# A change to a kernel

A Trainium2 kernel in Tile. Each change is traced through the code before it is run; then its result is given, and at the end why.

## The inputs

From the reference program:

~~~python
D_MODEL = 1024
BATCH = 1
SEQ = 512
DEPTH = 1
D_MIX = D_MODEL
D_SSM = D_MIX // 2
D_FNO = D_MIX - D_SSM
SSM_GROUP = 16
N_SSM_GROUPS = D_SSM // SSM_GROUP
SSM_STATE = 64
N_FOURIER_GROUPS = 4
FOURIER_GROUP = D_FNO // N_FOURIER_GROUPS
DT_MIN = 1e-3
DT_MAX = 1e-1
PEER_HEADS = 8
PEER_NKEYS = 128
PEER_EXPERTS = PEER_NKEYS * PEER_NKEYS
PEER_TOPK = 16
PEER_QDIM = 256
PEER_HALF = PEER_QDIM // 2
PEER_BLOCK = 128
RMS_EPS = 1e-6
kernel_name = "hybrid_s5_fnet_peer_encoder_block"
~~~

The reference program's inputs, by name, type and shape:

~~~text
x: float32 [1, 512, 1024]
norm1_g: float32 [1, 1024]
w_in: float32 [1, 1024, 1024]
ssm_a_re: float32 [1, 2, 32, 64]
ssm_a_im: float32 [1, 2, 32, 64]
ssm_log_step: float32 [1, 2, 32]
ssm_b_re: float32 [1, 2, 32, 64, 16]
ssm_b_im: float32 [1, 2, 32, 64, 16]
ssm_c_re: float32 [1, 2, 32, 16, 64]
ssm_c_im: float32 [1, 2, 32, 16, 64]
ssm_d: float32 [1, 32, 16]
w_glu: float32 [1, 512, 512]
w_fourier: float32 [1, 4, 128, 128]
w_out: float32 [1, 1024, 1024]
norm2_g: float32 [1, 1024]
w_query: float32 [1, 1024, 2048]
sub_keys: float32 [1, 8, 2, 128, 128]
expert_u: float32 [1, 16384, 1024]
expert_v: float32 [1, 16384, 1024]
final_g: float32 [1024]
~~~

## The kernel

This version passes the check below. Parts that the changes do not touch are left out, as marked.

~~~python
import math
from contextlib import ExitStack
import numpy as np
import concourse.bass as bass
import concourse.tile as tile
from concourse import mybir
from concourse.masks import make_identity
FT = mybir.dt.float32
FR = mybir.dt.float32r
I32 = mybir.dt.int32
U32 = mybir.dt.uint32
AF = mybir.ActivationFunctionType
OP = mybir.AluOpType
AX = mybir.AxisListType
S, D = 512, 1024
NT = S // 128
KD = D // 128
NGRP, PST, CG = 32, 64, 16
TC = 8
NCH = S // TC
HEADS, TOPK = 8, 16
# ... lines 22 to 25 left out
TD = NDENSE * 128
JA = 90
IG = 8
# ... lines 29 to 47 left out
POSITIONS = [[n for n, (a, b) in enumerate(CANDS) if (a + 1) * (b + 1) <= r1] for _, r1 in RANKS]
C1 = 6.28125
C2 = float(np.float32(2 * math.pi - C1))
C3 = float(np.float32(2 * math.pi - C1 - float(np.float32(2 * math.pi - C1))))
PI_LO = 3.1415925
def bc(ap, shape):
    return ap.to_broadcast(shape)
def build(ctx, tc, A, dbg=None, stop=None):
    nc = tc.nc
    ve, se, ge, te = nc.vector, nc.scalar, nc.gpsimd, nc.tensor
    consts = ctx.enter_context(tc.tile_pool(name="consts", bufs=1))
    keep = ctx.enter_context(tc.tile_pool(name="keep", bufs=1))
    blk = ctx.enter_context(tc.tile_pool(name="blk", bufs=2))
# ... lines 61 to 63 left out
    dram = ctx.enter_context(tc.tile_pool(name="dram", bufs=1, space=bass.MemoryType.DRAM))
# ... lines 65 to 68 left out
    def acc_stage(bufs, fixed=None):
        accs.close()
        acc_pool[:] = accs.enter_context(tc.tile_pool(name="pacc", bufs=bufs, space=bass.MemoryType.PSUM)), bufs
        if fixed:
            return accs.enter_context(tc.tile_pool(name=fixed, bufs=1, space=bass.MemoryType.PSUM)).tile([128, 512], FT, name=fixed)
    def mm_bank():
        return bank("mm", 2)
    def misc_bank():
        return bank("misc", 2)
    def mm3(ps, ah, al, bh, bl, first, last):
        te.matmul(ps, lhsT=ah, rhs=bh, start=first, stop=False)
        te.matmul(ps, lhsT=ah, rhs=bl, start=False, stop=False)
        te.matmul(ps, lhsT=al, rhs=bh, start=False, stop=last)
    pace = [None]
    def split(raw, shape, hi, lo, eng=None):
        se.activation(hi, raw, AF.Copy)
        ins = (eng or ve).tensor_tensor(lo, raw, hi.bitcast(FT), OP.subtract)
# ... lines 86 to 89 left out
    ident = consts.tile([128, 128], FT, name="ident")
    make_identity(nc, ident)
    eps = consts.tile([128, 1], FT, name="eps")
    ve.memset(eps, EPS)
    ssd = consts.tile([128, 4], FT, name="ssd")
    nc.sync.dma_start(ssd, A["ssm_d"])
    xv = A["x"].rearrange("(k j) d -> j k d", j=TC)
    ov = A["out"].rearrange("(k j) d -> j k d", j=TC)
    def load_x(pool):
        x = [pool.tile([128, D], FT, name=f"x{i}") for i in range(NT)]
# ... lines 100 to 103 left out
    def rstd_of(ss):
        r = keep.tile([128, 1], FT, tag="rstd", bufs=4, name="rstd")
        se.activation(r, ss, AF.Sqrt, bias=eps, scale=1.0 / D)
        ve.reciprocal(r, r)
        return r
    def sumsq(xt, scr):
        ss = keep.tile([128, 1], FT, tag="ss", bufs=4, name="ss")
        se.activation(scr, xt, AF.Square, accum_out=ss)
        return ss
    def row(pool, name, tag=None, bufs=1):
        t = pool.tile([128, D], FT, name=name, tag=tag or name, bufs=bufs)
        nc.sync.dma_start(t, bass.AP(tensor=A[name].tensor, offset=A[name].offset, ap=[[0, 128], [1, D]]))
        return t
    def normed(xt, out, g, scr=None):
        r = rstd_of(sumsq(xt, out if scr is None else scr))
        ve.scalar_tensor_tensor(out, xt, r, g, op0=OP.mult, op1=OP.mult)
    def turned_parts(t, hi, lo, i, bank=misc_bank):
        cs = slice(i * 128, (i + 1) * 128)
        pss = []
        for k in range(0, KD, 4):
            ps = bank()
            for a in range(4):
                te.transpose(ps[:, a * 128:(a + 1) * 128], t[:, (k + a) * 128:(k + a + 1) * 128], ident)
            pss.append(ps[:, :].rearrange("p (k t) -> p k t", k=4))
        for k, src in zip(range(0, KD, 4), pss):
            se.activation(hi[:, k:k + 4, cs], src, AF.Copy)
            ve.tensor_tensor(lo[:, k:k + 4, cs], src, hi[:, k:k + 4, cs].bitcast(FT), OP.subtract)
    left = ExitStack()
    ygp = left.enter_context(tc.tile_pool(name="ygp", bufs=1))
    fpl = left.enter_context(tc.tile_pool(name="fT", bufs=1))
    s5 = ExitStack()
    sc = s5.enter_context(tc.tile_pool(name="s5c", bufs=1, side="right"))
    sw = s5.enter_context(tc.tile_pool(name="s5w", bufs=1, side="right"))
    pro = ExitStack()
    sp = pro.enter_context(tc.tile_pool(name="pro", bufs=1))
    ctx.enter_context(tc.manual_schedule())
    hs_ = ExitStack()
    hp = hs_.enter_context(tc.tile_pool(name="hT", bufs=1, side="right"))
    hTh = hp.tile([128, KD, S], FR, name="hTh")
    hTl = hp.tile([128, KD, S], FR, name="hTl")
    zpair = [ygp.tile([128, 2, S], FT, tag=f"z{q}", name=f"zc{q}") for q in range(2)]
    zc = [zpair[q // 2][:, q % 2] for q in range(4)]
    yg = zc
    zd = dram.tile([4, TC, 128, NCH], FT, name="zd")
    yd = dram.tile([4, 128, 8, NCH], FT, name="yd")
    kd = dram.tile([8, CG, 4, (2 * TC - 1) * CG], FT, name="kd")
    def load(pool, name, shape, src=None, queue=None):
        t = pool.tile(shape, FT, name=name)
        (queue or nc.sync).dma_start(t, A[name] if src is None else src)
        return t
    def w_raw(c):
        raw = blk.tile([128, 1024], FT, tag="raw", bufs=3, name="raw")
        nc.sync.dma_start(raw.rearrange("p (k c) -> p k c", k=KD),
                          A["w_in"][:, c * 128:(c + 1) * 128].rearrange("(k p) c -> p k c", p=128))
        return raw
    def w_parts(raw, eng=None):
        h, l = (blk.tile([128, 1024], FR, tag=t, bufs=3, name=t) for t in ("whi", "wlo"))
        split(raw, None, h, l, eng)
        return [t.rearrange("p (k c) -> p k c", k=KD) for t in (h, l)]
    def zT(ps, w, ts=slice(0, S)):
        h, l = w
        for k in range(KD):
            mm3(ps[:, ts], h[:, k], l[:, k], hTh[:, k, ts], hTl[:, k, ts], k == 0, k == KD - 1)
    def z_ssm(q, ps):
        se.activation(zc[q], ps, AF.Copy)
        nc.scalar.dma_start(zd[q].rearrange("j r k -> r j k"), zc[q].rearrange("r (j k) -> r j k", j=TC)[:, ::-1])
    def cmul(pool, ore, oim, ar, ai, br, bi, shape, conj_b=False, neg_im=False, eng=None):
        e = eng or ve
        t1, t2 = (pool.tile(shape, FT, tag=f"{'gm' if eng else 'cm'}{c}", name=f"cm{c}") for c in (1, 2))
        e.tensor_tensor(t1, ar, br, OP.mult)
        e.tensor_tensor(ore, ai, bi, OP.mult)
        e.tensor_tensor(ore, t1, ore, OP.add if conj_b else OP.subtract)
        e.tensor_tensor(t2, ai, br, OP.mult)
        e.tensor_tensor(oim, ar, bi, OP.mult)
        if neg_im:
            flat = (lambda t: t.rearrange("p g n c -> p (g n c)")) if len(shape) == 4 else (lambda t: t)
            ve.scalar_tensor_tensor(flat(oim), flat(t2), -1.0, flat(oim), op0=OP.mult, op1=OP.subtract)
        else:
            e.tensor_tensor(oim, t2, oim, OP.subtract if conj_b else OP.add)
    G = NGRP
    warm = consts.tile([128, 1], FT, name="warm")
    se.activation(warm, eps, AF.Exp)
    lam = load(sp, "ssm_lam", [128, 3, G])
    are, aim, lst = (lam[:, c] for c in range(3))
    def load_tile(i):
        xt = sw.tile([128, D], FT, tag="v", bufs=3, name="xt") if i < 3 else sw.tile([128, D], FT, tag="win", name="xt")
        for h in range(2):
            nc.sync.dma_start(xt[h * 64:(h + 1) * 64], xv[2 * i + h])
        return xt
    xt = [load_tile(0)]
    g1 = row(sw, "norm1_g", tag="winT", bufs=2)
    xt.append(load_tile(1))
    raws = [w_raw(0)]
    xt.append(load_tile(2))
    raws.append(w_raw(1))
    xt.append(load_tile(3))
# ... lines 200 to 207 stand in the diff
    ve.tensor_tensor(dre, are, step, OP.mult)
    r1 = sp.tile([128, G], FT, name="r1")
# ... lines 210 to 216 stand in the diff
    for m in range(6):
        ve.tensor_scalar(ang[:, 1 + m], ang[:, 0], float(TC * 2 ** m), None, op0=OP.mult)
    rnd = sp.tile([128, NA, G], FT, name="rnd")
    ve.tensor_scalar(rnd, ang, 1.0 / (2 * math.pi), MAGIC, op0=OP.mult, op1=OP.add)
    ve.tensor_scalar(rnd, rnd, MAGIC, None, op0=OP.subtract)
    for c in (C1, C2, C3):
        ve.scalar_tensor_tensor(ang, rnd, -c, ang, op0=OP.mult, op1=OP.add)
    ve.tensor_scalar(ang, ang, PI_LO, -PI_LO, op0=OP.min, op1=OP.max)
    csn = sp.tile([128, 2, NA, G], FT, name="csn")
# ... lines 226 to 242 stand in the diff
        normed(xt[i], xt[i], g1, sw.tile([128, D], mybir.dt.bfloat16, tag="cm2", name="scr"))
# ... lines 244 to 254 stand in the diff
    ve.tensor_tensor(pw[:, 0, 1], r1, csn[:, 0, 0], OP.mult)
    ve.tensor_tensor(pw[:, 1, 1], r1, csn[:, 1, 0], OP.mult)
    n = 1
    while n < TC:
        shp = [128, n, G]
        cmul(sw, pw[:, 0, n + 1:2 * n + 1], pw[:, 1, n + 1:2 * n + 1], pw[:, 0, 1:n + 1], pw[:, 1, 1:n + 1],
# ... lines 261 to 285 stand in the diff
    cmul(sw, kap[:, 0], kap[:, 1], num, pw[:, 1, 1], are, aim, [128, G], conj_b=True)
    den = sp.tile([128, 2, G], FT, name="den")
    ve.tensor_tensor(den[:, 0], are, are, OP.mult)
    ve.tensor_tensor(den[:, 1], aim, aim, OP.mult)
    ve.tensor_tensor(den[:, 0], den[:, 0], den[:, 1], OP.add)
    ve.reciprocal(den[:, 0], den[:, 0])
    ve.tensor_tensor(kap, kap, bc(den[:, 0:1], [128, 2, G]), OP.mult)
    ck = sc.tile([128, 2, G, CG], FT, name="ck")
    shp = [128, G, CG]
    cmul(sw, ck[:, 0], ck[:, 1], cre, cim, bc(kap[:, 0, :, None], shp), bc(kap[:, 1, :, None], shp), shp)
    pro.close()
    fT = []
    zf = {}
    def z_fourier(g, w, ks):
        if ks.start == 0:
            zf[g] = acc_bank()
        ps = zf[g]
        h, l = w
        for k in ks:
            mm3(ps, h[:, k], l[:, k], hTh[:, k], hTl[:, k], k == 0, k == KD - 1)
        if ks.stop == KD:
            h = fpl.tile([128, S], FR, tag=f"fTh{g}", name="fTh")
            l = fpl.tile([128, S], FR, tag=f"fTl{g}", name="fTl")
            se.activation(h, ps, AF.Copy)
# ... lines 310 to 351 stand in the diff
            ps = mm_bank()
# ... lines 353 to 359 stand in the diff
            se.activation(kb0[:, a2:a2 + 2], pv2[32:48, :, TC * CG:(TC + 1) * CG], AF.Copy)
        ve.tensor_tensor(kf[0:16, :, 0:CG], kf[0:16, :, 0:CG], kb0, OP.add)
        nc.sync.dma_start(kd[n, :, :, 0:(TC - 1) * CG], kf[32:48, :, CG:TC * CG])
        nc.sync.dma_start(kd[n, :, :, (TC - 1) * CG:], kf[0:16, :, 0:TC * CG])
    def toeplitz(n):
        toep = sw.tile([128, GQ, TC * CG], FT, name="toep", bufs=2)
        for g in range(GQ):
            src = kd[n, :, g]
            nc.sync.dma_start(toep[:, g], bass.AP(tensor=src.tensor, offset=src.offset,
# ... lines 369 to 420 stand in the diff
    ends = {}
    def states_load(n, pool=sw, tag="yT"):
        if n % 2:
            yT = ends[n] = pool.tile([128, S], FT, tag=tag, name="yT")
            nc.sync.dma_start(yT.rearrange("r (i k) -> r i k", i=TC), yd[n // 2].rearrange("(i c) g k -> (c g) i k", i=TC))
    def states_end(n):
        if n % 2:
            q, yT = n // 2, ends.pop(n)
            ve.scalar_tensor_tensor(yT, zc[q], ssd[:, q:q + 1], yT, op0=OP.mult, op1=OP.add)
# ... lines 430 to 441 stand in the diff
        fstate["a"] = ash, asl
    traw = {}
    def table_load(i):
        traw[i] = raw = blk.tile([128, 2, 512], FT, tag="raw", bufs=3, name="raw")
        nc.sync.dma_start(raw, A["dft_t"][:, i * 128:(i + 1) * 128].rearrange("c p t -> p c t"))
    def table(i, c):
        h = fp.tile([128, 512], FR, tag=f"tbh{c}", name="tbh")
        l = fp.tile([128, 512], FR, tag=f"tbl{c}", name="tbl")
        split(traw[i][:, c], None, h, l, ge)
        fstate["tab", c] = h, l
    def columns(i):
        ash, asl = fstate["a"]
        pqh = fp.tile([128, 4, 2, 128], FR, tag="pqh", name="pqh")
        pql = fp.tile([128, 4, 2, 128], FR, tag="pql", name="pql")
        for a2 in range(2):
            ps = mm_bank()
            for a in range(2):
                g = 2 * a2 + a
                cs = slice(i * 128, (i + 1) * 128)
                mm3(ps[:, a * 256:(a + 1) * 256], fT[g][0][:, cs], fT[g][1][:, cs],
                    ash[:, g].rearrange("p c d -> p (c d)"), asl[:, g].rearrange("p c d -> p (c d)"), True, True)
            dh, dl = (t[:, 2 * a2:2 * a2 + 2].rearrange("p g c d -> p (g c d)") for t in (pqh, pql))
            se.activation(dh, ps, AF.Copy)
            ve.tensor_tensor(dl, ps, dh.bitcast(FT), OP.subtract)
        fstate["pq"] = pqh, pql
    def rows(i, c):
        (th, tl), (pqh, pql) = fstate["tab", c], fstate["pq"]
        if i + c == 0:
            fstate["acc"] = [acc_bank() for _ in range(4)]
        fac = fstate["acc"]
        for g in range(4):
            mm3(fac[g], pqh[:, g, c], pql[:, g, c], th, tl, i + c == 0, i == NT - 1 and c == 1)
    w.append(w_parts(raws[3]))
# ... lines 475 to 477 left out
    for q in range(2):
        zT(zp[q], w[q], slice(256, 512))
        z_ssm(q, zp[q])
    raws = [w_raw(4), w_raw(5)]
    inputs(0)
    zT(zp[2], w[2])
    w.append(w_parts(raws[0]))
    z_ssm(2, zp[2])
    turned_in(0)
    weights_in(1)
    zT(zp[3], w[3])
    kernels(0)
    toeplitz(0)
    weights_out(1)
    weights_turn(1)
    z_ssm(3, zp[3])
    w = w[4]
    states_in(0)
    wg, yp, mix = [], [], {}
    graw = {}
    def glu_load(k):
        graw[k] = raw = blk.tile([128, 2, 512], FT, tag="raw", bufs=3, name="raw")
        nc.sync.dma_start(raw, A["w_glu"][k * 128:(k + 2) * 128].rearrange("(a p) c -> p a c", a=2))
    def glu_weights(k):
        h = gp.tile([128, 512], FR, name=f"wgh{k}")
        l = gp.tile([128, 512], FR, name=f"wgl{k}")
        split(graw[k // 2 * 2][:, k % 2], None, h, l, ge)
        wg.append((h, l))
    def glu_input(k, eng=None):
        h, l = ((gp.tile([128, S], FR, name=f"yg{p}{k}") if k < 3 else fp.tile([128, S], FR, tag=f"pq{p}", name="yg"))
                for p in "hl")
        split(yg[k], None, h, l, eng)
        yp.append((h, l))
# ... lines 511 to 516 stand in the diff
        if n == 0:
            z_fourier(0, w, range(0, 4))
        turned_in(n + 1)
        scan(n)
        if n:
            states_load(n - 1)
        if n < 2:
            raws.append(w_raw(6 + n))
        if n + 2 < 8:
            weights_in(n + 2)
        if 0 < n < 3:
            z_fourier(n, w, range(0, 4))
        elif n == 3:
            z_fourier(n, w, range(0, KD))
            hs_.close()
            fp = left.enter_context(tc.tile_pool(name="fo", bufs=1))
            gp = left.enter_context(tc.tile_pool(name="glu", bufs=1))
            fourier_weights()
        elif n:
            rows(n - 4, 0)
        kernels(n + 1)
        toeplitz(n + 1)
        if n + 2 < 8:
            weights_out(n + 2)
        if n > 3:
            table(n - 3, 0)
        if n < 3:
            z_fourier(n, w, range(4, 8))
            w = w_parts(raws[n + 1])
        elif n > 3:
            rows(n - 4, 1)
            table(n - 3, 1)
            if n < 6:
                table_load(n - 2)
# ... lines 551 to 565 left out
        if n == 6:
            glu_weights(2)
            glu_weights(3)
            glu_input(0, ge)
            glu_input(1, ge)
            glu_input(2, ge)
        states_in(n + 1)
        states_out(n)
    def wo_raw(k):
        raw = blk.tile([128, 1024], FT, tag="raw", bufs=3, name="raw")
        nc.sync.dma_start(raw, A["w_out"][k * 128:(k + 1) * 128])
        return raw
    def wo_parts(raw, eng, pool=None):
        h, l = ((pool or blk).tile([128, 1024], FR, tag=t, bufs=4 if pool else 3, name=t) for t in ("whi", "wlo"))
        split(raw, None, h, l, eng)
# ... lines 581 to 583 left out
    wo = {k: wo_parts(wr[k], ge) for k in (4, 5)}
    rows(3, 0)
    rows(3, 1)
    fac = fstate["acc"]
    ga = [mm_bank(), mm_bank()]
    def glu(cs, ks):
        for c in cs:
            for k in ks:
                o = slice(c * 128, (c + 1) * 128)
# ... lines 593 to 600 left out
    hnat = hpool.tile([128, D], FT, name="hnat")
    ms = left.enter_context(tc.tile_pool(name="ms", bufs=1))
    ga += [misc_bank(), misc_bank()]
    glu((2, 3), range(3))
    for g in range(4):
        h = fpl.tile([128, S], FR, tag=f"fTh{g}", name="mfh")
        l = fpl.tile([128, S], FR, tag=f"fTl{g}", name="mfl")
        se.activation(h, fac[g], AF.Copy)
        ve.tensor_tensor(l, fac[g], h.bitcast(FT), OP.subtract)
# ... lines 610 to 614 left out
    wo[7] = wo_parts(wr[7], ge, ms)
    wr = {k: wo_raw(k) for k in (0, 1)}
    def wo_part(i, k, first, last):
        cs = slice(i * 128, (i + 1) * 128)
        for f in range(2):
            fs = slice(f * 512, (f + 1) * 512)
            mm3(po[i][f], mix[k][0][:, cs], mix[k][1][:, cs], wo[k][0][:, fs], wo[k][1][:, fs], first, last)
    po = {i: [acc_bank() for _ in range(2)] for i in range(2)}
    states_end(7)
    glu_input(3)
    sg = [fp.tile([128, 2, S], FT, tag=t, name="sg") for t in ("ash", "asl")]
    se.activation(sg[0][:, 0, 0:1], eps, AF.Sigmoid)
    for n, k in enumerate((4, 5, 6, 7)):
# ... lines 628 to 630 left out
    mg = [tuple(fp.tile([128, S], FR, tag=f"tb{p}{c}", name="mg") for p in "hl") for c in range(2)]
    mg2 = [fp.tile([128, 2, S], FR, tag=f"pq{p}", name="mg") for p in "hl"]
    mg += [tuple(t[:, c] for t in mg2) for c in range(2)]
    for c in range(4):
        se.activation(sg[c // 2][:, c % 2], ga[c], AF.Sigmoid)
    wo[0] = wo_parts(wr[0], ge, ms)
    wo[1] = wo_parts(wr[1], ge, ms)
    wr = {k: wo_raw(k) for k in (2, 3)}
    for c in range(4):
        ve.tensor_tensor(sg[c // 2][:, c % 2], sg[c // 2][:, c % 2], yg[c], OP.mult)
        mix[c] = mg[c]
        split(sg[c // 2][:, c % 2], None, *mix[c])
    for i, new in ((2, mm_bank), (3, misc_bank)):
        po[i] = [new() for _ in range(2)]
    for n, k in enumerate((6, 7, 4, 5)):
        for i in range(2, 4):
            wo_part(i, k, n == 0, False)
    wo[2] = wo_parts(wr[2], ge, ms)
# ... lines 649 to 663 left out
    st = {}
# ... lines 665 to 667 left out
    T, V, G = [0.0], [0.0], [0.0]
    def on_ve(us):
        V[0] = max(V[0], T[0]) + us
    def on_ge(us):
        G[0] = max(G[0], T[0]) + us
    start = None
    def block_tile(tag, dt):
        return blk.tile([128, 1024], dt, tag=tag, bufs=3, name=tag)
    def load_gates(g, n):
        if n == 0:
            st["g", g] = vpool.tile([128, TD, IG], FT, tag="gb", bufs=2, name="gb")
        ts = slice(n * TD // 4, (n + 1) * TD // 4)
        nc.sync.dma_start(st["g", g][:, ts], gd[g, :, ts])
    def load(p):
        kind, b = seq[p]
        st["raw", p] = raw = block_tile("raw", FT)
        if kind == "v":
            nc.sync.dma_start(raw, A["expert_v"][b * 128:(b + 1) * 128])
            if b not in FRESH and b not in HELD:
                st["p", b] = pt = vpool.tile([128, TD], FT, tag="pre", bufs=5, name="pre")
                nc.sync.dma_start(pt, pre_d[KEPT.index(b)])
            if b == 0:
                for n in range(4):
                    load_gates(0, n)
            elif 2 <= b % IG <= 5 and b // IG + 1 < 128 // IG:
                load_gates(b // IG + 1, b % IG - 2)
            return
        src = A["w_query"][:, b * 128:(b + 1) * 128].rearrange("(k p) c -> p k c", p=128) if kind == "q" else A["expert_uT"][b]
        nc.sync.dma_start(raw.rearrange("p (k c) -> p k c", k=KD), src)
    def parts(p):
        kind, b = seq[p]
        raw, h, l = st.pop(("raw", p)), block_tile("whi", FR), block_tile("wlo", FR)
        st["hl", p] = h, l
        if kind != "v":
            if max(G[0], T[0]) + LOWP <= T[0] + STEP[seq[max(p - 2, 0)][0]] + STEP[seq[p - 1][0]]:
                split(raw, None, h, l, ge)
                on_ge(LOWP)
                on_ve(HELDUP)
            else:
                split(raw, None, h, l)
# ... lines 708 to 710 left out
        pt, gb = st.pop(("p", b)), st["g", b // IG]
        ah = vpool.tile([128, TD], FR, tag="ah", bufs=3, name="ah")
        al = vpool.tile([128, TD], FR, tag="al", bufs=3, name="al")
        st["a", b] = ah, al
        ve.tensor_tensor(pt, pt, gb[:, :, b % IG], OP.mult)
        split(raw, None, h, l)
        split(pt, None, ah, al)
    def product(p):
        kind, b = seq[p]
        if ("ps", p) in st:
            return
        h, l = st.pop(("hl", p))
        if kind == "v":
            last.append((b, *st.pop(("a", b)), h, l))
            if 128 - LAST <= b < 127:
                return
            for i in range(NDENSE):
                cs = slice(i * 128, (i + 1) * 128)
                for f in range(2):
                    fs = slice(f * 512, (f + 1) * 512)
# ... lines 731 to 736 left out
        st["ps", p] = ps = mm_bank()
        for k in range(KD):
            mm3(ps[:, :n], h[:, k], l[:, k], h2h[:, k, :n], h2l[:, k, :n], k == 0, k == KD - 1)
    def early(ps):
        yield
        for p in ps:
            st["ps", p] = mm_bank()
        for n in range(2):
            ts = slice(n * 256, (n + 1) * 256)
            for p in ps:
                h, l = (t.rearrange("p (k c) -> p k c", k=KD) for t in st["hl", p])
                for k in range(KD):
                    mm3(st["ps", p][:, ts], h[:, k], l[:, k], h2h[:, k, ts], h2l[:, k, ts], k == 0, k == KD - 1)
            yield
    def after(p):
        kind, b = seq[p]
        if kind == "q":
            st["qT", b] = qT = qpool.tile([128, S], FT, tag="qT", bufs=2, name="qT")
            se.activation(qT, st.pop(("ps", p)), AF.Copy)
        elif kind == "u":
# ... lines 757 to 760 left out
            se.activation(pt, st.pop(("ps", p))[:, :TD], AF.Gelu)
            if p < PA and b not in HELD:
                nc.scalar.dma_start(pre_d[KEPT.index(b)], pt)
            else:
                st["p", b] = pt
    def added(i):
        for f in range(2):
            fs = slice(f * 512, (f + 1) * 512)
            ve.tensor_tensor(x[i][:, fs], po[i][f], x[i][:, fs], OP.add)
    load(0)
    load(1)
    ahead = early((0, 1))
    for i in range(NT):
# ... lines 774 to 778 left out
        xn[i] = hnat if i >= NDENSE else ygp.tile([128, D], FT, tag=f"z{i % 2}", name="xn")
        normed(x[i], xn[i], g2)
# ... lines 781 to 793 left out
    gpool = ctx.enter_context(tc.tile_pool(name="gpool", bufs=2))
    tk = ExitStack()
    topk = tk.enter_context(tc.tile_pool(name="topk", bufs=1))
    NI = A["iota"].shape[0]
    ramp = topk.tile([128, 4 * 4 * NCAND], FT, tag="one", name="ramp")[:, :NI]
    nc.sync.dma_start(ramp, bass.AP(tensor=A["iota"].tensor, offset=A["iota"].offset, ap=[[0, 128], [1, NI]]))
    iota = acc_stage(3, "iota")
    se.activation(iota[:, :NI], ramp, AF.Copy)
# ... lines 802 to 806 left out
    qpool = qk.enter_context(tc.tile_pool(name="query", bufs=1))
    keys = qpool.tile([128, 16, 128], FT, name="keys")
    nc.sync.dma_start(keys, A["sub_keys"])
    tiles = [*range(NDENSE, NT), *range(NDENSE)]
    def best(rows):
        for k in (slice(0, 8), slice(8, 16)):
            for out, pos, src in rows:
                ve.max(out[:, k], src)
            for out, pos, src in rows:
                ve.max_index(pos[:, k], out[:, k], src)
            if k.start == 0:
                for out, pos, src in rows:
                    ve.match_replace(src, out[:, k], src, NEG)
# ... lines 820 to 822 left out
    def later(us, emit):
        due.append((max(V[0], T[0]) + us, emit))
# ... lines 825 to 828 left out
    def choose(i, nh):
# ... lines 830 to 834 left out
        for h0 in range(0, HEADS, nh):
            while heads[0] < h0 + nh:
                yield None
            hs = slice(h0, h0 + nh)
            cs = slice(2 * h0, 2 * h0 + 2 * nh)
# ... lines 840 to 843 left out
            ve.tensor_scalar(iv[:, :, 0], iv[:, :, 0], 128.0, None, op0=OP.mult)
            cand = topk.tile([128, HEADS, NCAND], FT, tag="cand", name="cand")[:, :nh]
            cide = [topk.tile([128, HEADS, len(p)], FT, tag=f"cide{len(p)}", name="cide")[:, :nh] for p in POSITIONS]
            for dst, src, n in ((cand, vv, TOPK), *((c, iv, r1) for c, (_, r1) in zip(cide, RANKS))):
                o = a = 0
                while a < n:
# ... lines 850 to 853 left out
                    ve.tensor_tensor(out, bc(src[:, :, 1, None, 0:m], shr), bc(src[:, :, 0, a:a + r, None], shr), OP.add)
# ... lines 855 to 863 left out
            shp = [128, nh, TOPK]
            ve.tensor_tensor(gate[:, hs], top, bc(top[:, :, 0:1], shp), OP.subtract)
            later(1, lambda hs=hs: se.activation(gate[:, hs], gate[:, hs], AF.Exp))
            posf = topk.tile([128, HEADS, TOPK], FT, tag="posf", name="posf")[:, :nh]
            ve.tensor_copy(posf, pos)
            for (r0, r1), ce, o in zip(RANKS, cide, (128, 128 + len(POSITIONS[0]), 0)):
                m = ce.shape[2]
                for h in range(0, nh, 4):
# ... lines 872 to 876 left out
                    ve.tensor_tensor(one, bc(iota[:, None, None, o:o + m], shq), bc(posf[:, h:h + g, r0:r1, None], shq), OP.is_equal)
                    yield cost
                    ve.tensor_tensor(one, one, bc(ce[:, h:h + g, None, :], shq), OP.mult)
                    yield cost
                    ve.tensor_reduce(eid[:, h0 + h:h0 + h + g, r0:r1], one, AX.X, OP.add)
# ... lines 882 to 885 left out
            def share(hs=hs, shp=shp):
                on_ve(0.6)
                gs_ = topk.tile([128, HEADS], FT, tag="gs", bufs=2, name="gs")
                ve.tensor_reduce(gs_[:, :shp[1]], gate[:, hs], AX.X, OP.add)
                ve.reciprocal(gs_[:, :shp[1]], gs_[:, :shp[1]])
                ve.tensor_tensor(gate[:, hs], gate[:, hs], bc(gs_[:, :shp[1], None], shp), OP.mult)
# ... lines 892 to 904 left out
    def turn(i):
        df, gate = sel.pop(i)
        ps = misc_bank()
        te.transpose(ps[:, 0:128], df[:, 0], ident)
        te.transpose(ps[:, 128:256], df[:, 1], ident)
        te.transpose(ps[:, 256:384], gate.rearrange("p h k -> p (h k)"), ident)
        turned[i] = tT = topk.tile([128, 3, 128], FT, tag="tT", bufs=3, name="tT")
        se.activation(tT.rearrange("p c t -> p (c t)"), ps[:, :384], AF.Copy)
    TS = 16
    hots = []
    stages = {}
    def spread(i, t0):
        tT = turned[i]
        hot = topk.tile([128, 2, 4, 128], FT, tag="hot", bufs=NHOT, name="hot")
        shp = [128, 2, 4, 128]
        ve.tensor_tensor(hot, bc(iota[:, None, None, :128], shp), bc(tT[:, 0:2, t0:t0 + 4, None], shp), OP.is_equal)
# ... lines 921 to 923 left out
    def weigh(upto):
        while fresh and fresh[0][0] <= upto:
            _, i, t0, hot = fresh.pop(0)
            tT = turned[i]
            for a in range(4):
                se.activation(hot[:, 0, a], hot[:, 0, a], AF.Copy, scale=tT[:, 2, t0 + a:t0 + a + 1])
# ... lines 930 to 934 left out
    def gates4():
        i, t0, hot = hots.pop(0)
        T[0] += GATES
        ps = acc_bank()
        for a in range(4):
            te.matmul(ps[:, a * 128:(a + 1) * 128], lhsT=hot[:, 1, a], rhs=hot[:, 0, a], start=True, stop=True)
# ... lines 941 to 944 left out
        se.activation(stg[:, :, o:o + 4].rearrange("p i t e -> p t i e"),
                      ps[:, :].rearrange("p (t i e) -> p t i e", t=4, e=IG), AF.Copy)
        if o + 4 == TS:
            t1 = i * 128 + t0 + 4 - TS
            nc.scalar.dma_start(gd[:, :, t1:t1 + TS].rearrange("g p t e -> p g (t e)"),
# ... lines 950 to 964 left out
    def work():
        chosen, made = choices(), spreads()
        for us in made:
            if us is None:
                us = next(chosen, None)
            yield us
# ... lines 971 to 974 left out
    def gathered(i):
# ... lines 976 to 978 left out
        def fetch(n):
            if n < len(order):
                on_ge(ADDRESS)
                table, m = order[n]
                rows[n] = row = gpool.tile([128, D], FT, tag="row", bufs=NROW, name="row")
                ge.indirect_dma_start(out=row[:, :], out_offset=None, in_=A[table],
# ... lines 985 to 988 left out
        for n, (table, m) in enumerate(order):
            hs = slice(m, m + TOPK)
            if table == "expert_u":
                scr = gpool.tile([128, D], mybir.dt.bfloat16, tag="gscr", bufs=1, name="gscr")
                ve.scalar_tensor_tensor(scr, rows.pop(n), 1.0, hnat, op0=OP.mult, op1=OP.mult, accum_out=pr[:, m:m + 1])
                on_ve(ROW)
                if m % TOPK == TOPK - 1:
                    hs = slice(m + 1 - TOPK, m + 1)
                    later(1, lambda hs=hs: se.activation(pr[:, hs], pr[:, hs], AF.Gelu))
            else:
                if m % TOPK == 0:
                    ve.tensor_tensor(pr[:, hs], pr[:, hs], gt[:, hs], OP.mult)
                ve.scalar_tensor_tensor(x[i], rows.pop(n), pr[:, m:m + 1], x[i], op0=OP.mult, op1=OP.add)
# ... lines 1002 to 1004 left out
    gather = (None for i in range(NDENSE, NT) for _ in gathered(i))
# ... lines 1006 to 1011 left out
    def scores(c):
        qT, kt = st.pop(("qT", c)), keys[:, c]
        pp = misc_bank()
        for i in range(NT):
            te.matmul(pp[:, i * 128:(i + 1) * 128], lhsT=qT[:, i * 128:(i + 1) * 128], rhs=kt, start=True, stop=True)
        so = qpool.tile([128, NT, 128], FT, tag="so", bufs=3, name="so")
        se.activation(so.rearrange("p i k -> p (i k)"), pp, AF.Copy)
        st["so", c] = so
    def final(i):
        if not fin:
            fin.append(row(vpool, "final_g"))
        r = rstd_of(sumsq(x[i], vpool.tile([128, D], mybir.dt.bfloat16, name="scr")))
        ve.scalar_tensor_tensor(x[i], x[i], r, fin[0], op0=OP.mult, op1=OP.mult)
# ... lines 1025 to 1028 left out
    def planned(ahead):
        while V[0] < T[0] + ahead:
            us = next(todo, None)
            if us is None:
                break
            on_ve(us)
    never = math.inf
    for p in range(-4, N):
        if p + 4 == PA:
            for us in todo:
                if us is None:
# ... lines 1040 to 1048 left out
            vpool = ctx.enter_context(tc.tile_pool(name="vpool", bufs=2))
            acc = [[acc_bank() for _ in range(2)] for _ in range(2)] + [[misc_bank() for _ in range(2)]]
        overdue(T[0])
        gates(T[0])
        if 1 < p + 4 < N:
            load(p + 4)
# ... lines 1055 to 1063 left out
        if 2 <= p <= 17:
            so = st.pop(("so", p - 2))
# ... lines 1066 to 1084 left out
    for i in range(NDENSE):
        for f in range(2):
            fs = slice(f * 512, (f + 1) * 512)
            ve.tensor_tensor(x[i][:, fs], acc[i][f], x[i][:, fs], OP.add)
        final(i)
def layouts(inputs):
# ... lines 1091 to 1094 left out
    perm = np.arange(512).reshape(4, 8, CG).transpose(0, 2, 1).reshape(-1)
    cols = np.concatenate([perm, np.arange(512, 1024)])
    t = np.arange(S).reshape(NCH, TC).T.reshape(-1)
    ph = np.outer(t, t) % S * (2 * np.pi / S)
    qc = np.outer(np.arange(128), np.arange(128)) % 128 * (2 * np.pi / 128)
    arr = {
# ... lines 1101 to 1107 left out
        "ssm_b": np.stack([a[f"ssm_b_{n}"][0].transpose(0, 2, 1, 3).reshape(128, NGRP, CG) for n in ("re", "im")], 1),
        "ssm_c": np.stack([a[f"ssm_c_{n}"][0].transpose(0, 3, 1, 2).reshape(128, NGRP, CG) for n in ("re", "im")], 1),
        "ssm_d": c(a["ssm_d"][0].reshape(512)[perm].reshape(4, 128).T),
        "w_glu": c(a["w_glu"][0][perm][:, perm]),
        "w_fourier": c(a["w_fourier"][0]),
# ... lines 1113 to 1118 left out
        "dft_c": (np.concatenate([np.cos(qc), np.sin(qc)], 1) / 256).astype(np.float32),
# ... lines 1120 to 1123 left out
def kernel(**inputs):
# ... lines 1125 to 1128 left out
    A = {n: nc.dram_tensor(f"in_{n}_dram", v.shape, mybir.dt.from_np(v.dtype), kind="ExternalInput").ap()
         for n, v in arr.items()}
    A["out"] = nc.dram_tensor("out_0_dram", [S, D], FT, kind="ExternalOutput").ap()
    with tile.TileContext(nc) as tc, ExitStack() as ctx:
        build(ctx, tc, A)
    r = run_bass_kernel_spmd(nc, [{f"in_{n}_dram": v for n, v in arr.items()}], core_ids=[0])
    return r.results[0]["out_0_dram"].reshape(1, S, D)
~~~

## The check

Each version is built for the chip and then run in the instruction-level simulator with its race detector on. The run must end, and the outputs must be finite and agree with the reference within bounds. A version can fail by a data race, a semaphore race, a deadlock, NaN or inf, wrong values, a read of memory that it has not written, or a refusal by the build. The simulator fills memory that was never written with NaN and refuses most reads of bytes that still belong to an earlier tile. Tile gives a tile its slot at its first write; tiles of one tag take their slots in the order in which the code first writes them, while other ready work may be reordered; a deadlock over slots is found when the kernel is built. The race detector takes semaphore waits and drains, with what follows from them, as order. Queue order serves between TensorE's matmuls and transposes, except in the row-tile case below; on another engine it does not order a compute instruction's write after an earlier compute instruction's read, whatever the distance. It also counts as data races, when nothing orders them, two engines on one PSUM bank and 32-partition quadrant, reads included; two matmuls from different row tiles of one tiling mode into one bank and quadrant; and two Pool instructions in which different Q7 cores both read or both write the same 16 partitions, the cores being counted from each operand's start partition. A wait on an engine's compute instruction covers its earlier compute instructions. Most reads of SBUF or PSUM bytes last written under another tensor's name are refused, padding included.

## Change 1, to the kernel above

~~~diff
--- before.py
+++ after.py
@@ -200,8 +200,6 @@
     raws.append(w_raw(2))
     (bre, bim), (cre, cim) = ((t[:, 0], t[:, 1]) for t in (load(p, n, [128, 2, G, CG]) for p, n in ((sc, "ssm_b"), (sp, "ssm_c"))))
     raws.append(w_raw(3))
-    wf = load(sc, "w_fourier", [128, 4, 128], A["w_fourier"].rearrange("g q d -> q g d"))
-    dch = load(sc, "dft_c", [128, 256])
     step = sp.tile([128, G], FT, name="step")
     se.activation(step, lst, AF.Exp)
     dre = sp.tile([128, G], FT, name="dre")
@@ -210,7 +208,7 @@
     se.activation(r1, dre, AF.Exp)
     r8 = sc.tile([128, G], FT, name="r8")
     se.activation(r8, dre, AF.Exp, scale=float(TC))
-    se.activation(warm, eps, AF.Sqrt)
+    se.activation(warm, eps, AF.Sin)
     NA = 7
     ang = sp.tile([128, NA, G], FT, name="ang")
     ve.tensor_tensor(ang[:, 0], aim, step, OP.mult)
@@ -226,17 +224,36 @@
     cang = sp.tile([128, NA, G], FT, name="cang")
     ve.scalar_tensor_tensor(cang, ang, -1.0, ang, op0=OP.mult, op1=OP.max)
     ve.tensor_scalar(cang, cang, -1.0, math.pi / 2, op0=OP.mult, op1=OP.add)
+    se.activation(csn[:, 1], ang, AF.Sin)
+    se.activation(csn[:, 0], cang, AF.Sin)
     rot = sc.tile([128, 2, G, NCH], FT, name="rot")
-    ve.memset(rot[:, 0, :, 0:1], 1.0)
-    ve.memset(rot[:, 1, :, 0:1], 0.0)
+    ge.memset(rot[:, 0, :, 0:1], 1.0)
+    ge.memset(rot[:, 1, :, 0:1], 0.0)
+    for m in range(6):
+        for c in range(2):
+            se.activation(rot[:, c, :, 2 ** m], csn[:, c, 1 + m], AF.Copy)
+    se.activation(warm, eps, AF.Sqrt)
+    def turns(m, gs, eng=None):
+        n = 2 ** m
+        shp = [128, gs.stop - gs.start, n - 1]
+        cmul(sw, rot[:, 0, gs, n + 1:2 * n], rot[:, 1, gs, n + 1:2 * n], rot[:, 0, gs, 1:n], rot[:, 1, gs, 1:n],
+             bc(rot[:, 0, gs, n:n + 1], shp), bc(rot[:, 1, gs, n:n + 1], shp), shp, eng=eng)
+    for m in range(1, 5):
+        turns(m, slice(0, G))
+    for h in range(2):
+        gs = slice(h * G // 2, (h + 1) * G // 2)
+        turns(5, gs, ge)
     pw = sp.tile([128, 2, TC + 1, G], FT, name="pw")
     ve.memset(pw[:, 0, 0], 1.0)
     ve.memset(pw[:, 1, 0], 0.0)
     GQ = 4
-    W = NCH + 1
     bbs = [sw.tile([128, 2, GQ, 48], FT, name=f"bb{n}") for n in range(2)]
     for t in bbs:
         ge.memset(t, 0.0)
+    usp = [sw.tile([128, 8, NCH + 2], FT, name=f"us{n}") for n in range(2)]
+    for t in usp:
+        ge.memset(t[:, :, 0:1], 0.0)
+        ge.memset(t[:, :, NCH + 1:], 0.0)
     zp = [acc_bank() for _ in range(4)]
     w = []
     for i in range(NT):
@@ -244,11 +261,6 @@
         if i:
             turned_parts(xt[i - 1], hTh, hTl, i - 1)
             w.append(w_parts(raws[i - 1], ge))
-    se.activation(csn[:, 1], ang, AF.Sin)
-    se.activation(csn[:, 0], cang, AF.Sin)
-    for m in range(6):
-        for c in range(2):
-            se.activation(rot[:, c, :, 2 ** m], csn[:, c, 1 + m], AF.Copy)
     se.activation(warm, eps, AF.Gelu)
     for q in range(2):
         zT(zp[q], w[q], slice(0, 256))
@@ -261,25 +273,14 @@
              bc(pw[:, 0, n:n + 1], shp), bc(pw[:, 1, n:n + 1], shp), shp)
         n *= 2
     turned_parts(xt[3], hTh, hTl, 3)
-    def turns(m, gs, eng):
-        n = 2 ** m
-        shp = [128, gs.stop - gs.start, n - 1]
-        cmul(sw, rot[:, 0, gs, n + 1:2 * n], rot[:, 1, gs, n + 1:2 * n], rot[:, 0, gs, 1:n], rot[:, 1, gs, 1:n],
-             bc(rot[:, 0, gs, n:n + 1], shp), bc(rot[:, 1, gs, n:n + 1], shp), shp, eng=eng)
-    for m in range(1, 4):
-        turns(m, slice(0, G), ge)
-    pe_ = sp.tile([128, 2, TC + 1, G], FT, name="pe_")
-    pi = sc.tile([128, 2, TC, G], FT, name="pi")
-    shp = [128, TC + 1, G]
-    cmul(sw, pe_[:, 0], pe_[:, 1], pw[:, 0], pw[:, 1],
-         bc(csn[:, 0, 1:2], shp), bc(csn[:, 1, 1:2], shp), shp, conj_b=True)
-    for c in range(2):
-        ve.tensor_copy(pi[0:64, c], pe_[0:64, c, 0:TC])
-        ve.tensor_copy(pi[64:128, c], pe_[64:128, c, TC:0:-1])
-    pv = sc.tile([128, 2, TC + 1, G], FT, name="pv")
-    ve.tensor_copy(pv[0:64], pw[0:64])
-    for c in range(2):
-        ve.tensor_copy(pv[64:128, c], pw[64:128, c, ::-1])
+    pi = sc.tile([128, 3, TC, G], FT, name="pi")
+    for c, (src, sign) in enumerate(((1, -1.0), (0, 1.0), (1, 1.0))):
+        ve.tensor_scalar(pi[0:64, c], pw[0:64, src, 0:TC], sign, None, op0=OP.mult)
+        ve.tensor_scalar(pi[64:128, c], pw[64:128, src, TC:0:-1], sign, None, op0=OP.mult)
+    pv = sc.tile([128, 3, TC + 1, G], FT, name="pv")
+    for c, (src, sign) in enumerate(((0, 1.0), (1, -1.0), (0, -1.0))):
+        se.activation(pv[0:64, c], pw[0:64, src], AF.Copy, scale=sign)
+        se.activation(pv[64:128, c], pw[64:128, src, ::-1], AF.Copy, scale=sign)
     kap = sp.tile([128, 2, G], FT, name="kap")
     num = sp.tile([128, G], FT, name="num")
     ve.tensor_scalar(num, pw[:, 0, 1], -1.0, None, op0=OP.add)
@@ -310,42 +311,45 @@
             ve.tensor_tensor(l, ps, h.bitcast(FT), OP.subtract)
             fT.append((h, l))
     s5v, s5i, s5t, s5k, s5u, s5x = ({} for _ in range(6))
+    def products(e, tag, out, ar, ai, p, gs):
+        n = p.shape[2]
+        shp = [128, GQ, 2 * n, CG]
+        tmp = sw.tile(shp, FT, tag=tag, name=tag)
+        o = out.rearrange("p g c n i -> p g (c n) i")
+        pa, pb = (p[:, c:c + 2].rearrange("p c n g -> p (c n) g")[:, :, gs].rearrange("p m g -> p g m") for c in (0, 1))
+        e.tensor_tensor(o, bc(ar[:, gs, None, :], shp), bc(pa[:, :, :, None], shp), OP.mult)
+        e.tensor_tensor(tmp, bc(ai[:, gs, None, :], shp), bc(pb[:, :, :, None], shp), OP.mult)
+        e.tensor_tensor(o, o, tmp, OP.add)
     def weights_out(n):
         gs = slice(n * GQ, (n + 1) * GQ)
-        v = sw.tile([128, 2, GQ, TC + 1, CG], FT, name="v", bufs=3)
-        shp = [128, GQ, TC + 1, CG]
-        pvq = pv[:, :, :, gs].rearrange("p c n g -> p c g n")
-        cmul(sw, v[:, 0], v[:, 1], bc(ck[:, 0, gs, None, :], shp), bc(ck[:, 1, gs, None, :], shp),
-             bc(pvq[:, 0, :, :, None], shp), bc(pvq[:, 1, :, :, None], shp), shp, neg_im=True)
+        v = sw.tile([128, GQ, 2, TC + 1, CG], FT, name="v", bufs=3)
+        products(ve, "cm", v, ck[:, 0], ck[:, 1], pv, gs)
         bb = bbs[n % 2]
         for c, t in ((0, bre), (1, bim)):
             se.activation(bb[0:64, c, :, 0:16], t[0:64, gs], AF.Copy)
             se.activation(bb[64:128, c, :, 32:48], t[64:128, gs], AF.Copy)
-        rc = sw.tile([128, GQ, W], FT, name="rc", bufs=2)
-        se.activation(rc, bc(r8[:, gs, None], [128, GQ, W]), AF.Copy)
-        s5v[n] = v, bb, rc
+        rc = sw.tile([128, 2, GQ, NCH], FT, name="rc", bufs=2)
+        se.activation(rc, bc(r8[:, None, gs, None], [128, 2, GQ, NCH]), AF.Copy)
+        sg = sw.tile([128, 2, GQ, NCH], FT, name="sg", bufs=2)
+        for c, sign in enumerate((1.0, -1.0)):
+            se.activation(sg[:, c], rot[:, 1, gs], AF.Copy, scale=sign)
+        s5v[n] = v, bb, rc, sg
     def weights_in(n):
         gs = slice(n * GQ, (n + 1) * GQ)
-        win = s5i[n] = sw.tile([128, 2, GQ, TC, CG], FT, name="win")
-        shp = [128, GQ, TC, CG]
-        piq = pi[:, :, :, gs].rearrange("p c n g -> p c g n")
-        cmul(sw, win[:, 0], win[:, 1], bc(bre[:, gs, None, :], shp), bc(bim[:, gs, None, :], shp),
-             bc(piq[:, 0, :, :, None], shp), bc(piq[:, 1, :, :, None], shp), shp, eng=ge)
+        win = s5i[n] = sw.tile([128, GQ, 2, TC, CG], FT, name="win")
+        products(ge, "gm", win, bim, bre, pi, gs)
     def weights_turn(n):
-        gs = slice(n * GQ, (n + 1) * GQ)
-        turns(4, gs, ge)
-        turns(5, gs, ge)
-        ge.memset(s5v[n][2][:, :, 0:1], 0.0)
+        ge.memset(s5v[n][2][:, :, :, 0:1], 0.0)
     def turned_in(n):
         win = s5i.pop(n)
         winT = s5t[n] = sw.tile([128, 2, GQ, 128], FT, name="winT", bufs=2)
         for c in range(2):
             ps = mm_bank()
             for a in range(GQ):
-                te.transpose(ps[:, a * 128:(a + 1) * 128], win[:, c, a].rearrange("p n c -> p (n c)"), ident)
+                te.transpose(ps[:, a * 128:(a + 1) * 128], win[:, a, c].rearrange("p n c -> p (n c)"), ident)
             se.activation(winT[:, c].rearrange("p g n -> p (g n)"), ps, AF.Copy)
     def kernels(n):
-        v, bb, rc = s5v[n]
+        v, bb = s5v[n][:2]
         kf = sw.tile([48, GQ, (TC + 1) * CG], FT, name="kf")
         kb0 = sw.tile([16, GQ, CG], FT, name="kb0")
         for a2 in range(0, GQ, 2):
@@ -353,7 +357,7 @@
             for a in range(2):
                 o = ps[:48, a * 256:a * 256 + (TC + 1) * CG]
                 for c in range(2):
-                    te.matmul(o, lhsT=bb[:, c, a2 + a], rhs=v[:, c, a2 + a].rearrange("p n c -> p (n c)"),
+                    te.matmul(o, lhsT=bb[:, c, a2 + a], rhs=v[:, a2 + a, c].rearrange("p n c -> p (n c)"),
                               start=c == 0, stop=c == 1)
             pv2 = ps[:, :].rearrange("p (a n) -> p a n", a=2)
             se.activation(kf[:, a2:a2 + 2], pv2[:48, :, 0:(TC + 1) * CG], AF.Copy)
@@ -369,52 +373,50 @@
                                                   ap=[[CG, TC], [GQ * (2 * TC - 1) * CG, CG], [1, TC * CG]]))
         s5k[n] = toep
     def inputs(q):
-        us = s5u[q] = sw.tile([128, 8, NCH], FT, name="us", bufs=2)
-        nc.sync.dma_start(us, zd[q].rearrange("j (c g) k -> (j c) g k", g=8))
+        us = s5u[q] = usp[q % 2]
+        nc.sync.dma_start(us[:, :, 1:NCH + 1], zd[q].rearrange("j (c g) k -> (j c) g k", g=8))
+    s5b = []
     def states_in(n):
-        gs = slice(n * GQ, (n + 1) * GQ)
         q, go = n // 2, n % 2 * GQ
         winT = s5t.pop(n)
         u = s5u[q][:, go:go + GQ]
-        b = misc_bank()
-        bv = b[:, :].rearrange("p (c g k) -> p c g k", c=2, g=GQ)
+        if not s5b:
+            s5b.extend(misc_bank()[:, :].rearrange("p (c g k) -> p c g k", c=2, g=GQ) for _ in range(2))
+        bv = s5b[0]
         for g in range(GQ):
             for c in range(2):
-                te.matmul(bv[0:64, c, g], lhsT=winT[:, c, g, 0:64], rhs=u[:, g], start=True, stop=True)
-                te.matmul(bv[64:128, c, g], lhsT=winT[:, c, g, 64:128], rhs=u[:, g, ::-1], start=True, stop=True)
-        s5x[n] = bv, u
+                te.matmul(bv[0:64, c, g], lhsT=winT[:, c, g, 0:64], rhs=u[:, g, 0:NCH], start=True, stop=True)
+                te.matmul(bv[64:128, c, g], lhsT=winT[:, c, g, 64:128], rhs=u[:, g, NCH + 1:1:-1], start=True, stop=True)
+        s5x[n] = u[:, :, 1:NCH + 1]
     def scan(n):
         gs = slice(n * GQ, (n + 1) * GQ)
-        bv, u = s5x[n]
+        bv, st = s5b
         rc = s5v[n][2]
-        shp = [128, GQ, NCH]
-        bt = sw.tile([128, 2, GQ * W], FT, name="bt", bufs=2)
-        btv = bt.rearrange("p c (g w) -> p c g w", w=W)
-        ve.memset(btv[:, :, :, 0:1], 0.0)
-        cmul(sw, btv[:, 0, :, 1:], btv[:, 1, :, 1:], bv[:, 0], bv[:, 1], rot[:, 0, gs], rot[:, 1, gs], shp, conj_b=True)
-        st = sw.tile([128, 2, GQ * W], FT, name="st")
-        for c in range(2):
-            ve.tensor_tensor_scan(st[:, c], rc.rearrange("p g w -> p (g w)"), bt[:, c], 0.0, OP.mult, OP.add)
-        stv = st.rearrange("p c (g w) -> p c g w", w=W)[:, :, :, :NCH]
-        sx = sw.tile([128, 2, GQ, NCH], FT, name="sx", bufs=2)
-        rq = [rot[:, c, gs] for c in range(2)]
-        ta, tb = (sw.tile(shp, FT, tag=f"cm{c}", name=f"cm{c}") for c in (1, 2))
-        for c, oper in ((0, OP.subtract), (1, OP.add)):
-            ve.tensor_tensor(ta, stv[:, c], rq[0], OP.mult)
-            ve.tensor_tensor(tb, stv[:, 1 - c], rq[1], OP.mult)
-            ve.tensor_tensor(sx[0:64, c], ta[0:64], tb[0:64], oper)
-            ve.tensor_tensor(sx[64:128, c, :, ::-1], ta[64:128], tb[64:128], oper)
-        s5x[n] = u, sx
+        shp = [128, 2, GQ, NCH]
+        cosines, sines = bc(rot[:, 0:1, gs], shp), s5v[n][3]
+        tm = sw.tile(shp, FT, name="tm")
+        ve.tensor_tensor(tm, bv, cosines, OP.mult)
+        ve.tensor_tensor(bv, bv, sines, OP.mult)
+        ve.tensor_tensor(st, tm, bv[:, ::-1], OP.subtract)
+        flat = st.rearrange("p c g k -> p (c g k)")
+        ve.tensor_tensor_scan(flat, rc.rearrange("p c g k -> p (c g k)"), flat, 0.0, OP.mult, OP.add)
+        tm = sw.tile(shp, FT, name="tm")
+        ve.tensor_tensor(tm, st, cosines, OP.mult)
+        ve.tensor_tensor(st, st, sines, OP.mult)
+        sx = sw.tile(shp, FT, name="sx", bufs=2)
+        ve.tensor_tensor(sx[0:64], tm[0:64], st[0:64, ::-1], OP.add)
+        ve.tensor_tensor(sx[64:128, :, :, ::-1], tm[64:128], st[64:128, ::-1], OP.add)
+        s5x[n] = s5x[n], sx
     def states_out(n):
         q, go = n // 2, n % 2 * GQ
         u, sx = s5x.pop(n)
         v, toep = s5v.pop(n)[0], s5k.pop(n)
-        py = misc_bank()
+        py = s5b[1].rearrange("p c g k -> p (c g k)")
         for g in range(GQ):
             o = py[:, g * NCH:(g + 1) * NCH]
             te.matmul(o, lhsT=toep[:, g], rhs=u[:, g], start=True, stop=False)
             for c in range(2):
-                te.matmul(o, lhsT=v[:, c, g, 1:].rearrange("p n c -> p (n c)"), rhs=sx[:, c, g], start=False, stop=c == 1)
+                te.matmul(o, lhsT=v[:, g, c, 1:].rearrange("p n c -> p (n c)"), rhs=sx[:, c, g], start=False, stop=c == 1)
         ys = sw.tile([128, GQ, NCH], FT, name="ys")
         se.activation(ys.rearrange("p g k -> p (g k)"), py[:, :GQ * NCH], AF.Copy)
         nc.scalar.dma_start(yd[q, :, go:go + GQ], ys)
@@ -430,12 +432,17 @@
             se.activation(yg[q], yT, AF.Gelu)
             dump(f"yg{q}", yg[q])
     fstate = {}
+    def fourier_load():
+        fstate["w"] = raw = blk.tile([128, 1024], FT, tag="raw", bufs=3, name="raw")
+        nc.sync.dma_start(raw[:, 0:512].rearrange("q (g d) -> q g d", g=4), A["w_fourier"].rearrange("g q d -> q g d"))
+        nc.sync.dma_start(raw[:, 512:768], A["dft_c"])
     def fourier_weights():
+        wf, dch = fstate["w"][:, 0:512], fstate["w"][:, 512:768]
         ash = fp.tile([128, 4, 2, 128], FR, tag="ash", name="ash")
         asl = fp.tile([128, 4, 2, 128], FR, tag="asl", name="asl")
         for c in range(2):
             ps = acc_bank()
-            te.matmul(ps, lhsT=dch[:, c * 128:(c + 1) * 128], rhs=wf.rearrange("q g d -> q (g d)"), start=True, stop=True)
+            te.matmul(ps, lhsT=dch[:, c * 128:(c + 1) * 128], rhs=wf, start=True, stop=True)
             psv = ps[:, :].rearrange("p (g d) -> p g d", g=4)
             se.activation(ash[:, :, c], psv, AF.Copy)
             ve.tensor_tensor(asl[:, :, c], psv, ash[:, :, c].bitcast(FT), OP.subtract)
@@ -511,6 +518,8 @@
     for n in range(7):
         if n % 2 == 0 and n < 6:
             inputs(n // 2 + 1)
+        if n == 2:
+            fourier_load()
         if n == 3:
             table_load(0)
             table_load(1)
~~~

### Trace

1. Hunks in order.
 - Prologue loads: `wf` (2048 B) and `dch` (1024 B) leave pool `sc`. `warm` is now set for Sin.
 - Rotations: Sin, the `rot` copies and `turns(1..4)` on VectorE, `turns(5, …, ge)` on Pool. `rot` edges come from Pool memsets. `usp` is two tiles [128,8,66] in `sw` with zeroed edge columns; `W` is gone.
 - `pe_` goes. `pi` becomes [128,3,8,32] and `pv` [128,3,9,32].
 - `products` has new tags `cm` and `gm` in `sw`. `v` and `win` are reordered to g,c. `rc` is now [128,2,4,64] and `sg` is new; both have bufs=2.
 - `kernels` and `turned_in`: indices only.
 - `inputs`, `states_in`, `scan`, `states_out`: both misc banks held as `s5b`, scan in PSUM, new `tm`. `bt` and the SBUF `st` are gone.
 - `fourier_load`: `wf`/`dch` go into a `raw` slot at n == 2.

2. Are the signs of `products` right? For `win` the call passes `bim, bre, pi` with pi = (-im, re, im). c=0 gives -bim·im + bre·re; c=1 gives bim·re + bre·im. That is the complex product. For `v`, pv = (re, -im, -re). c=0 gives ck_re·re - ck_im·im; c=1 gives -ck_re·im - ck_im·re, which matches the old `neg_im`. In `p[:, c:c+2]` the strides n·G and G merge for `(c n)`, and each operand has three free dims.

3. Does dropping `pe_` change the states? The forward operand is `u[:, g, 0:NCH]`: column 0 is zero, columns 1..63 are chunks 0..62. The backward slice `NCH + 1:1:-1` runs 65 down to 2, 64 entries, with the zero at 65 first. So entry k holds b of chunk k-1, rotated by conj(rot[k]). The recurrence is x_k = r8·e^{i8θ}·x_{k-1} + b_{k-1}, which needs no conjugate factor. The old factor corrected an unshifted input. `rc[..., 0:1]` is cleared, so the flat 512-long scan restarts at each of the 8 (c,g) rows.

4. Rotation signs: `sg` = (sin, -sin). st[0] = re·cos - (im·(-sin)) = re·cos + im·sin, and st[1] = im·cos - re·sin, the conjugate rotation. Afterwards sx[0] = re·cos - im·sin and sx[1] = im·cos + re·sin. Correct.

5. Are the PSUM operands legal? `tensor_tensor(tm, bv, cosines)`, `(bv, bv, sines)` and `(st, tm, bv[:, ::-1])` have one PSUM input each. The scan takes `rc` from SBUF and `flat` from PSUM, and writes fp32. The Trainium skill's PSUM page allows at most one PSUM tensor input per VectorE instruction and 4-byte writes. Each view is 2·4·64 = 512 fp32, one bank. Pool sees only SBUF in `products(ge, …)`. The partition halves 0:64 and 64:128 match across operands.

6. Can the held banks race or starve? `s5b` requests both `misc_bank()` tiles at `states_in(0)`, after `turned_parts(xt[3], …)`. The printed loop uses mm and acc banks otherwise. The next printed misc request is `ga += [misc_bank(), misc_bank()]`, after the loop. `states_in(n+1)` follows `scan(n)`'s reads of `bv`, and `states_out(n)` writes `s5b[1]` after `sx` is read. Both are dependencies on the same tile, which get waits. Each `start=True` group in `py` finishes before the next begins, so cleared written-bits lose no partial sum.

7. First writers: `us` edges come from `ge.memset`, columns 1..64 from the DMA. `rot` column 0 is memset, powers 2^m are copied, and the rest come from turns 1..5 (3; 5–7; 9–15; 17–31; 33–63). The unwritten tail of the Fourier `raw` (768..1023) is not read.

8. Does the extra `raw` request jam its three slots? At n=2 the slots hold w_raw(6), w_raw(7) and the Fourier tile. `w_parts(raws[2])` ran at n=1 and `w_parts(raws[3])` runs at n=2, so table_load(0) and (1) at n=3 find slots. `fourier_weights` later in n=3 frees the third.

9. Does SBUF still hold everything? The peak to test is n = 6: `sc` and `sw` are live on the right (`states_in(7)` follows), and `fp` and `gp` are open on the left.
 - Left base: consts about 608, rstd/ss 256, blk 9·4096 = 36864, ygp 8192, fpl 8·2048 = 16384. Sum 62304.
 - fp: ash, asl, pqh, pql 16384, tables 8192: 24576. gp: eight weights 16384, six inputs 12288: 28672. Left total 115552.
 - `sc` before: ssm_b 4096, r8 128, rot 16384, pi 2048, pv 2304, ck 4096, wf 2048, dch 1024: 32128.
 - `sw` before: v 13824, win 4096, winT 8192, bb 3072, us 4096, rc 2112, kf 2304, kb0 256, toep 4096, bt 4160, st 2080, sx 4096, ys 1024, yT 2048, cm1+cm2 4608, gm1+gm2 4096: 64160.
 - Before: 115552 + 32128 + 64160 = 211840.

10. The Trainium skill's SBUF page gives about 208 KiB per partition after the descriptor scratch, 212992 B. The passing version fits with about 1.1 KiB to spare. `glu_input` keeping only `k < 3` in `gp` and putting the fourth pair in `fp`'s `pq` tags agrees with so tight a peak.

11. The same sum afterwards.
 - `sc`: 4096 + 128 + 16384 + pi 3072 + pv 3456 + ck 4096 = 31232.
 - `sw`: v 13824, win 4096, winT 8192, bb 3072, usp 4224, rc 4096, sg 4096, kf 2304, kb0 256, toep 4096, tm 2048, sx 4096, ys 1024, yT 2048, cm1+cm2 4096, cm 4608, gm 4096, gm1+gm2 3968: 74240.
 - Total 115552 + 31232 + 74240 = 221024, which is about 8 KiB above the limit.
 The removals (`wf`, `dch`, `bt`, `st`) give back less than `cm`, `gm`, `sg`, `tm` and the wider `rc` add: right-hand growth is 9184 B against about 1,000 B free.

12. Could tags share bytes to escape this? `cm1`, `cm2`, `gm1`, `gm2` are idle in the loop, but each tag owns its slots while `sw` is open, and `cm`/`gm` are separate tags. Dropping `pe_` helps only `pro`, closed by then. Hidden lines could only add left-hand bytes, unless the builder call there sets a smaller scratch, which is not printed.

13. Weighing: arithmetic, signs, PSUM use, ordering and first writes all close. The one open fault is the space of `sw` beside `fp` and `gp`, met at build time on every schedule. The doubt is the exact limit, which the printed lines do not state. The forecast is a refusal for lack of SBUF space.

Verdict before the run: the build refuses it (chance of passing: 27 in 100).

### Result

The version was refused by the build.

~~~text
ValueError: Not enough space for pool "glu" with 28 kb per partition, max_allocated=0 in MemoryType.SB. There was 20 kb per partition left
  Pool allocated at kernel.py:542
  line 1141, in kernel: with tile.TileContext(nc) as tc, ExitStack() as ctx:
~~~

## Trying a fix

Steps 9 to 12 found it. The message's 28 kb for "glu" is their 28672 B; its 20 kb left matches about 212,800 - (221024 - 28672), so about 8 KiB are missing. The repair merges the one-at-a-time scratch tags within `sw`.

~~~diff
--- before.py
+++ after.py
@@ -170,8 +170,10 @@
     def cmul(pool, ore, oim, ar, ai, br, bi, shape, conj_b=False, neg_im=False, eng=None):
         e = eng or ve
-        t1, t2 = (pool.tile(shape, FT, tag=f"{'gm' if eng else 'cm'}{c}", name=f"cm{c}") for c in (1, 2))
+        tag = "gm" if eng else "cm"
+        t1 = pool.tile(shape, FT, tag=tag, name="cm1")
         e.tensor_tensor(t1, ar, br, OP.mult)
         e.tensor_tensor(ore, ai, bi, OP.mult)
         e.tensor_tensor(ore, t1, ore, OP.add if conj_b else OP.subtract)
+        t2 = pool.tile(shape, FT, tag=tag, name="cm2")
         e.tensor_tensor(t2, ai, br, OP.mult)
         e.tensor_tensor(oim, ar, bi, OP.mult)
@@ -258,5 +260,5 @@
     w = []
     for i in range(NT):
-        normed(xt[i], xt[i], g1, sw.tile([128, D], mybir.dt.bfloat16, tag="cm2", name="scr"))
+        normed(xt[i], xt[i], g1, sw.tile([128, D], mybir.dt.bfloat16, tag="cm", name="scr"))
         if i:
             turned_parts(xt[i - 1], hTh, hTl, i - 1)
@@ -395,5 +397,5 @@
         shp = [128, 2, GQ, NCH]
         cosines, sines = bc(rot[:, 0:1, gs], shp), s5v[n][3]
-        tm = sw.tile(shp, FT, name="tm")
+        tm = sw.tile(shp, FT, tag="cm", name="tm")
         ve.tensor_tensor(tm, bv, cosines, OP.mult)
         ve.tensor_tensor(bv, bv, sines, OP.mult)
@@ -401,5 +403,5 @@
         flat = st.rearrange("p c g k -> p (c g k)")
         ve.tensor_tensor_scan(flat, rc.rearrange("p c g k -> p (c g k)"), flat, 0.0, OP.mult, OP.add)
-        tm = sw.tile(shp, FT, name="tm")
+        tm = sw.tile(shp, FT, tag="cm", name="tm")
         ve.tensor_tensor(tm, st, cosines, OP.mult)
         ve.tensor_tensor(st, st, sines, OP.mult)
~~~

Tags `cm1`, `cm2`, `gm1`, `gm2` and `tm` vanish: 4096 + 3968 + 2048 = 10112 B saved, total 210912 B, about 1,900 B below the limit. `cm` stays 4608 B and `gm` 4096 B, large enough for every new user. Each scratch tile is last read before the next one's first write, so one slot cannot deadlock. The added waits change no value. What remains is a left-out user of an old tag, or a fault that the refusal hid. Chance of passing: 80 in 100.

The patched version passed the check.

The pass confirms that the space fault is cured and that the refusal hid no further fault. It fits the total of 210912 B but does not measure it, and the patched version was not run on a chip. The other tags give 8064 B and moving `tm` into `cm` 2048 B more; neither was tested alone. Given up are the separate slots, so scratch uses now wait for each other. The change's arithmetic is kept whole.

## Why change 1 failed

The rule is that a pool owns the slots of every tag as long as it is open, whether or not the tag is in use, and that pools open together must fit the limit that the Trainium skill's SBUF page gives. Before the change the products used `cmul`'s own tags, so loop and prologue shared their scratch bytes, and about 1.1 KiB stayed free.

On a chip. The build refuses this version, so no program exists and nothing reaches a chip.

The trace in hindsight. Steps 9 to 11 decided it, and their sum recounts. Step 9 sums at n = 6, which gives the right bytes; `gp` opens under `elif n == 3` and takes its whole size there, so the limit is already met at n = 3. Step 6 is false in "after `sx` is read": the matmuls of `states_out(n)` read `sx` themselves, and what precedes their writes to `s5b[1]` is `scan(n)`'s last read of `st` into `sx`; the dependency it claims still holds. The doubt in step 13 over the exact limit is settled only to within the message's whole kilobytes. Step 3 assumed that `weights_turn` clears `rc` for every group, which rests partly on left-out lines. The pass of the patched version, which keeps the arithmetic of the closed steps, bears out their outcome in the simulator.

To carry over. When a rewrite adds scratch under new tags in a pool that stays open, add every old tag still owned, idle or not, to the pools opened later, and compare with about 212,800 B per partition; sharing a tag between temporaries that are never live together pays once, for the largest.
